# A change to a kernel

A Trainium2 kernel in raw Bass. Each change is traced through the code before it is run; then its result is given, and at the end why.

## The inputs

From the reference program:

~~~python
D_MODEL = 1024
BATCH = 1
SEQ = 512
DEPTH = 1
HEAD_DIM = 128
MIX_WIDTH = D_MODEL
GDN_WIDTH = MIX_WIDTH // 2
RET_WIDTH = MIX_WIDTH - GDN_WIDTH
GDN_HEADS = GDN_WIDTH // HEAD_DIM
RET_HEADS = RET_WIDTH // HEAD_DIM
SHORT_CONV = 4
FFN_CONV = 3
D_FF = ((8 * D_MODEL // 3 + 255) // 256) * 256
CHUNK = 64
RET_ROPE_BASE = 10000.0
EPS = 1e-6
IN_SPLITS = (GDN_WIDTH, GDN_WIDTH, GDN_WIDTH, GDN_WIDTH, GDN_HEADS, GDN_HEADS,
             RET_WIDTH, RET_WIDTH, RET_WIDTH, RET_WIDTH)
IN_COLS = 4 * GDN_WIDTH + 2 * GDN_HEADS + 4 * RET_WIDTH
DEPTH_2 = 2
HEAD_DIM_2 = 64
Q_HEADS = 8
KV_HEADS = 2
GROUP = Q_HEADS // KV_HEADS
ATTN_WIDTH = Q_HEADS * HEAD_DIM_2
KV_WIDTH = KV_HEADS * HEAD_DIM_2
WINDOW = 128
BLOCK = 128
POOL_WIDTH = D_MODEL - ATTN_WIDTH
POOL_WINDOWS = (2, 4, 8, 16)
POOL_GROUPS = len(POOL_WINDOWS)
POOL_GC = POOL_WIDTH // POOL_GROUPS
EVEN_IN = ATTN_WIDTH + 2 * KV_WIDTH + ATTN_WIDTH + POOL_WIDTH + POOL_WIDTH
CONV_WIDTH = D_MODEL
CONV_K = 31
def setup_inputs(seed=0):
    out = dict(first_inputs(seed))
    for name, value in second_inputs(seed + 1).items():
        if name != "x":
            out[name + "_2"] = value
    return out
def setup_inputs(seed=0):
    import zlib
    import numpy as np
    out = dict(_drawn_inputs(seed))
    spreads = {}
    factors = {'gdn_norm_w': 4.504, 'mlp_norm_w': 2.939, 'a_sinks_2': 3.802, 'c_ln_b_2': 4.766}
    for name, (base, spread) in spreads.items():
        noise = np.random.default_rng([zlib.crc32(name.encode()), seed]).standard_normal(out[name].shape)
        drawn = base * np.exp(spread * noise) if base else spread * noise
        out[name] = __import__('jax').numpy.asarray(drawn.astype(out[name].dtype))
    for name, factor in factors.items():
        out[name] = (out[name] * factor).astype(out[name].dtype)
    return out
~~~

## The kernel

This version passes the check below. Parts that the changes do not touch are left out, as marked.

~~~python
import math
from contextlib import ExitStack
import numpy as np
import concourse.bass as bass
from concourse import mybir
P = 128
S = 512
D = 1024
KT = D // P
NB = S // P
H = 4
GW = H * P
# ... lines 13 to 31 left out
MUL, ADD, SUB = ALU.mult, ALU.add, ALU.subtract
# ... lines 33 to 41 left out
U1, U2, U3, U4, U5, U6, U7, U8 = 0, 32, 40, 84, 108, 126, 134, 158
# ... lines 43 to 83 left out
def squares_before(st):
    return 8 * (st if st < 3 else st - 1)
# ... lines 86 to 90 left out
def build(nc, a, const, out):
    ctx = ExitStack()
    with ctx:
# ... lines 94 to 96 left out
        def sem(name):
            return ctx.enter_context(nc.semaphore(name))
        RAW = at("raw", [P, 2, KT, 256], F32, 0)
        WH = at("w_hi", [P, 4, 4, P], F32R, 16384)
        WL = at("w_lo", [P, 4, 4, P], F32R, 24576)
        XA = at("x_a", [P, KT, 2, S], F32R, 32768)
        AR = 65536
        G = 204800
        IDENT = at("ident", [P, P], F32, G)
        ONES = at("ones", [P, P], F32, G + 512)
        RSTD = at("rstd", [P, S], F32, G + 1024)
        ACC = at("acc", [P, S], F32, G + 3072)
# ... lines 109 to 114 left out
        CB = at("const_bias", [P, 4], F32, G + 7232)
# ... lines 116 to 162 left out
        VBETA = SM[:, 1, :]
# ... lines 164 to 173 left out
        RES = at("res", [P, KT, S], F32, AR)
# ... lines 175 to 198 left out
        AS = at("att_small", [P, 8, 8], F32, A3 + 82368)
        SINK = at("sink", [P, QH], F32, A3 + 82624)
        SQ3 = at("sq3", [P, 2, S], F32, A3 + 82656)
        Y = at("y", [P, KT, S], F32, A3 + 57344)
# ... lines 203 to 209 left out
        SQ5 = at("sq5", [P, KT, S], F32, AR + 16384 + 16384)
# ... lines 211 to 216 left out
        REST = at("x_by_token", [P, NB, D], F32, A3)
        YTOK = at("y_by_token", [P, NB, D], F32, A3 + 57344)
        WPOST = at("post_w", [P, D], F32, A3 + 75776)
        PS = ctx.enter_context(nc.psum_tensor("ps", [P, 8, S], F32))
# ... lines 221 to 227 stand in the diff
        OFFSUM = PS[:, 7, :]
        RLN = PS[:, 6, :]
        raw_in = [sem("raw_in0"), sem("raw_in1")]
        w_hi, w_lo = sem("w_hi_ready"), sem("w_lo_ready")
        half_done = sem("half_done")
        bank_free = sem("bank_free")
        op_src, op_hi, op_lo = sem("op_src"), sem("op_hi"), sem("op_lo")
        sq_ready, acc_done = sem("sq_ready"), sem("acc_done")
        sqw_ready, accw_done = sem("weighted_sq_ready"), sem("weighted_acc_done")
        pre0_mean, pre0_rstd = sem("pre0_mean_ready"), sem("pre0_rstd_ready")
        stat_filled, rstd_ready = sem("stat_filled"), sem("rstd_ready")
# ... lines 239 to 266 left out
        rsq_ready, rssq_filled, rr_ready = sem("ret_sq"), sem("ret_ssq_filled"), sem("ret_rstd")
        tok_filled, tokv_ready, tokk_ready = sem("tok_filled"), sem("tok_v_ready"), sem("tok_k_ready")
        ks_filled, vb_corrected = sem("key_state_filled"), sem("values_corrected")
        u_filled, u_ready = sem("u_filled"), sem("u_ready")
# ... lines 271 to 276 stand in the diff
        pt_filled, pt_ready = sem("pt_filled"), sem("pt_ready")
        ov_filled, ov_taken = sem("att_o_filled"), sem("att_o_taken")
        pool_ready, py_filled, py_taken = sem("pooled_ready"), sem("pool_y_filled"), sem("pool_y_taken")
        ff_prod, ff_hi, ff_lo = sem("ff_product"), sem("ff_hi"), sem("ff_lo")
# ... lines 281 to 288 left out
        acc5_ready, dsum_ready, lnsum_filled = sem("pre1_squares_added"), sem("ln_dsum_ready"), sem("ln_sums_filled")
# ... lines 290 to 298 left out
        def vec(name, k=0):
            c = VEC_AT[name] + k
            return VEC[:, c:c + 1]
        @block.sync
        def _(sp):
            def rows(w, r0, n, c0):
                return w[r0:r0 + n * P, bass.ds(c0, 256)].rearrange("(k p) c -> p k c", p=P)
            def free_slot(p):
                sp.wait_ge(w_lo, split_when_free(p))
# ... lines 308 to 362 left out
            with sp.Fori(0, 11) as i:
                for s in range(2):
                    sp.wait_ge(w_lo, i * 8 + 4 * (U3 // 2 + s - 1))
# ... lines 366 to 402 left out
            for p in range(U7 // 2, U7 // 2 + 8):
# ... lines 404 to 409 left out
                if j == 2:
                    sp.wait_ge(op_src, 32)
# ... lines 412 to 449 left out
        def _(gp):
            def split_lo(n, later=0):
                gp.wait_ge(w_hi, later + n + 1)
                nc.gpsimd.tensor_tensor(ring_half(WL, n), raw_half(n), f32(ring_half(WH, n)), SUB) \
                    .then_inc(w_lo, 1)
# ... lines 455 to 457 left out
            nc.gpsimd.memset(ONES[:, :], 1.0).then_inc(ones_ready, 1)
            nc.gpsimd.memset(CB[:, 0:1], EPS).then_inc(ones_ready, 1)
            nc.gpsimd.memset(CB[:, 1:2], EPS * EPS * P).then_inc(ones_ready, 1)
            nc.gpsimd.memset(CB[:, 2:3], 1.0).then_inc(ones_ready, 1)
            for k, hi, lo in ((0, head_hi, head_lo), (2, w_hi, w_lo)):
                for n in range(2):
                    gp.wait_ge(hi, n + 1)
                    nc.gpsimd.tensor_tensor(WL[:, n, k:k + 2, :], RAW[:, 0, k:k + 2, n * P:(n + 1) * P],
                                            f32(WH[:, n, k:k + 2, :]), SUB).then_inc(lo, 1)
# ... lines 467 to 469 left out
            gp.wait_ge(gb_ready, 1)
            gp.wait_ge(c2_in, 80)
# ... lines 472 to 475 left out
            gp.wait_ge(m_ready, 1)
# ... lines 477 to 482 left out
            def tap_parts_made():
                gp.wait_ge(op_hi, 40)
# ... lines 485 to 489 left out
                for r in range(1, 4):
                    gp.wait_ge(tap_parts, 4 + r)
                    nc.gpsimd.tensor_tensor(EYE32[:, :], EYE32[:, :], IDENT[:, 32 * r:32 * r + 32], ADD) \
                        .then_inc(tap_parts, 1)
                gp.wait_ge(tap_rounded, 1)
                nc.gpsimd.tensor_tensor(DCWL[:, 1:32, :], DCW[:, :, :], f32(DCWH[:, 1:32, :]), SUB) \
                    .then_inc(tap_parts, 1)
                gp.wait_ge(tap_parts, 9)
# ... lines 498 to 504 stand in the diff
                    gp.wait_ge(cv_filled, k - 3)
                for part in parts:
                    taps = (DCWH, DCWL)[part]
                    w = TW0[:, part, :, :] if k == 0 else TW[:, k % 4, part, :, :]
# ... lines 509 to 511 left out
                        .then_inc(tapw_ready, 1)
            def add_square(i):
                gp.wait_ge(sq_ready, squares_before(5) + i + 1)
                if i > 1:
# ... lines 516 to 522 stand in the diff
                split_lo(2 * u + 1)
                if u == U6 + 3:
                    tap_parts_made()
                if u in (U6 + 4, U6 + 5):
                    tap_weights(0, parts=(u - U6 - 4,))
                for i in squares_added_at.get(u, ()):
# ... lines 529 to 532 left out
        def _(act):
# ... lines 534 to 538 left out
            def step(ins):
                steps[0] += 1
                ins.then_inc(achain, 1)
                act.wait_ge(achain, steps[0])
            def split_hi(n, i=None):
                p = unit_half(n)[0] // 2
                if n >= UNITS * 2:
                    return
                if n < 4:
                    act.wait_ge(first_in[p], 16)
                elif i is None:
                    act.wait_ge(raw_in[p % 2], 16 * loads_before(p))
                    act.wait_ge(half_done, n - 3)
                else:
                    act.wait_ge(raw_in[p % 2], i * 32 + 16 * loads_before(p))
                    act.wait_ge(half_done, i * 8 + n - 3)
                nc.scalar.activation(ring_half(WH, n), raw_half(n), ACT.Copy).then_inc(w_hi, 1)
# ... lines 556 to 558 left out
            def split_first(u):
                if u not in QUADS and u - 1 not in QUADS and u not in (U1 + 2, U1 + 3, U2 + 2):
                    split_hi(2 * u + 3)
            def split_second(u):
                if u not in QUADS and u + 1 not in QUADS and u not in (U1 + 1, U1 + 2, U2 + 1):
                    split_hi(2 * u + 4)
            def operand_hi(src, dst, scale):
                nc.scalar.activation(dst, src, ACT.Copy, scale=scale).then_inc(op_hi, 1)
            def square(st, k, src, dst):
                if k >= 2:
                    act.wait_ge(acc_done, squares_before(st) + k - 1)
                nc.scalar.activation(dst, src, ACT.Square).then_inc(sq_ready, 1)
# ... lines 571 to 579 stand in the diff
            table(EXP_SET)
            act.wait_ge(par_in, 16)
            act.wait_ge(ones_ready, 4)
            def x_operands(k0):
                for k in (k0, k0 + 1):
                    act.wait_ge(x_in[k], 16)
                    operand_hi(XT[:, k, :], XA[:, k, 0, :], vec("attn_norm_w", k))
            def x_squares(k0):
                for k in (k0, k0 + 1):
                    square(0, k, XT[:, k, :], SC[:, 2 + k % 2, :])
            act.wait_ge(x_in[0], 16)
            operand_hi(XT[:, 0, :], XA[:, 0, 0, :], vec("attn_norm_w", 0))
# ... lines 592 to 598 left out
            for n in range(2):
                nc.scalar.activation(WH[:, n, 2:4, :], RAW[:, 0, 2:4, n * P:(n + 1) * P], ACT.Copy) \
                    .then_inc(w_hi, 1)
# ... lines 602 to 622 left out
            def values(c):
                act.wait_ge(tok_filled, 2 * c + 2)
                for h in range(H):
                    nc.scalar.activation(VB[:, h, :], PS[:, 5, h * P:(h + 1) * P], ACT.Copy,
                                         scale=VBETA[:, 4 * c + h:4 * c + h + 1]).then_inc(tokv_ready, 1)
# ... lines 628 to 636 left out
            def inverse_columns(l):
                s = 1 << l
                for c in range(NB):
# ... lines 640 to 643 left out
                    nc.scalar.activation(t_, ps, ACT.Copy).then_inc(t_taken, 1)
            def output_squares(c, n):
                act.wait_ge(op_src, 4)
# ... lines 647 to 653 left out
            def ret_norm(r):
# ... lines 655 to 658 left out
                nc.scalar.activation(rr, rr, ACT.Exp, scale=-0.5).then_inc(rr_ready, 1)
            def ret_operand(h):
                act.wait_ge(op_src, h + 1)
# ... lines 662 to 830 left out
            def final_rstd():
                table(LN_EXP_SET)
                act.wait_ge(stat_filled, 3)
                step(nc.scalar.activation(RFIN[:, :], PS[:, 7, :], ACT.Ln, bias=CB[:, 0:1], scale=1.0 / D))
                nc.scalar.activation(RFIN[:, :], RFIN[:, :], ACT.Exp, scale=-0.5).then_inc(rstd_ready, 1)
            def pre0_deviation():
                act.wait_ge(pre0_mean, 1)
                step(nc.scalar.activation(RSTD[:, :], ACCW[:, :], ACT.Ln, bias=CB[:, 0:1]))
                nc.scalar.activation(RSTD[:, :], RSTD[:, :], ACT.Exp, scale=-0.5).then_inc(pre0_rstd, 1)
            def probs(j):
                act.wait_ge(sc_ready, j + 1)
                lo = P if j < 2 else 0
                for t in range(4):
                    nc.scalar.activation(SB[:, j % 2, t, lo:256], SB[:, j % 2, t, lo:256], ACT.Exp,
                                         bias=AS[:, 1, t:t + 1], accum_out=AS[:, 2, t:t + 1]) \
                        .then_inc(p_exp, 1)
                nc.scalar.activation(AS[:, 3, 0:4], AS[:, 3, 0:4], ACT.Exp).then_inc(p_exp, 1)
            for u in range(U5, U6):
# ... lines 849 to 857 left out
                if j == 0:
                    act.wait_ge(vt_filled, 1)
                    nc.scalar.activation(VS[:, :, :], PS[:, 7, :].rearrange("p (b d) -> p b d", b=NB),
                                         ACT.Copy).then_inc(vt_ready, 1)
                if 2 <= j <= 9:
                    act.wait_ge(pt_filled, j - 1)
                    lo = 1 if j - 2 < 2 else 0
                    nc.scalar.activation(PTS[:, :, lo:2, :],
                                         PS[:, 6:8, :].rearrange("p b (t w i) -> p (b t) w i", t=2, w=2)
                                         [:, :, lo:2, :], ACT.Copy).then_inc(pt_ready, 1)
                if 1 <= j <= 8:
                    probs(j - 1)
                if 2 <= j <= 9:
                    b, tp = (j - 2) // 2, (j - 2) % 2
                    act.wait_ge(ov_filled, j - 1)
                    nc.scalar.activation(MIXF[:, 2 * tp:2 * tp + 2, b * P:(b + 1) * P],
                                         PS[:, 6, 0:256].rearrange("p (t i) -> p t i", t=2),
                                         ACT.Copy).then_inc(ov_taken, 1)
                if j >= 0:
                    split_second(u)
                if j == 9:
                    act.wait_ge(py_filled, 1)
                    for g in range(4):
                        nc.scalar.activation(PL[:, g, :], MX[:, g, :], ACT.Copy,
                                             scale=vec("pool_scale", g)).then_inc(py_taken, 1)
                    act.wait_ge(bank_free, M5 + 10)
                    nc.scalar.activation(GA[:, :, :], GA[:, :, :], ACT.Silu).then_inc(gate_done, 1)
                if j == 10:
                    for t in range(4):
                        act.wait_ge(op_src, 16 + t + 1)
                        operand_hi(MIXF[:, t, :], XB[:, t, 0, :], 1.0)
                if j >= 9:
                    g = j - 9
                    act.wait_ge(bank_free, M5 + 14 + g + 1)
# ... lines 892 to 894 left out
            act.wait_ge(bank_free, M5 + 18)
            nc.scalar.activation(GB[:, 3, :], GB[:, 3, :], ACT.Silu).then_inc(gate_done, 1)
            for g in range(4):
                act.wait_ge(op_src, 20 + g + 1)
                operand_hi(MIXF[:, 4 + g, :], XB[:, 4 + g, 0, :], 1.0)
            split_hi(2 * U6 + 4)
            split_hi(2 * U6 + 5)
            for u in range(U6, U7):
                splits(u)
                k = u - U6
                if k == 1:
                    nc.scalar.activation(DCWH[:, 1:32, :], DCW[:, :, :], ACT.Copy).then_inc(tap_rounded, 1)
                if k >= 1:
                    act.wait_ge(bank_free, M6 + k)
                    square(4, k - 1, Y[:, k - 1, :], SQ3[:, (k - 1) % 2, :])
            table(LN_EXP_SET)
            act.wait_ge(half_done, 2 * U7)
            square(4, KT - 1, PS[:, (M6 + KT - 1) % 4, :], SQ3[:, 1, :])
# ... lines 913 to 927 stand in the diff
                nc.scalar.activation(b, b, ACT.Sigmoid).then_inc(sig_done, 1)
                act.wait_ge(glu_ready, k + 1)
                act.wait_ge(tap_parts, 9)
                if k >= 2:
                    act.wait_ge(cv_filled, k - 1)
                nc.scalar.activation(GH[:, k % 2, HEAD:], GLU[:, k % 2, :], ACT.Copy).then_inc(g_hi, 1)
            def gate_silu(n):
                act.wait_ge(bank_free, m7(n) + 1)
                nc.scalar.activation(GT3[:, n - 16, :], GT3[:, n - 16, :], ACT.Silu).then_inc(gate_done, 1)
            def last_phase(k):
                act.wait_ge(cv_filled, k + 1)
                for r in range(4):
                    nc.scalar.activation(CV[32 * r:32 * r + 32, k, :], PS[96:128, 4 + r, :], ACT.Copy) \
                        .then_inc(cv_copied, 1)
            def ln_square(k):
# ... lines 943 to 945 left out
                nc.scalar.activation(LSQ[:, k % 2, :], CV[:, k, :], ACT.Square).then_inc(lsq_ready, 1)
            def ln_tile(k):
                act.wait_ge(ln_in, k + 1)
                nc.scalar.activation(CV[:, k, :], CV[:, k, :], ACT.Silu, bias=vec("ln_b", k),
                                     scale=vec("ln_g", k)).then_inc(ln_done, 1)
            def ln_operand(k):
                act.wait_ge(op_src, 32 + k + 1)
                operand_hi(CV[:, k, :], XB[:, k, 0, :], 1.0)
            for n in range(24):
                u = U7 + n
# ... lines 956 to 962 stand in the diff
                        gated(n // 2 - 1)
                    if n - 1 >= 16:
                        gate_silu(n - 1)
                if n >= 2:
                    split_hi(2 * u + 4)
# ... lines 968 to 971 left out
                if n == 21:
                    table(LN_EXP_SET)
                    act.wait_ge(var_ready, 1)
                    step(nc.scalar.activation(LOGVAR, ACC[:, :], ACT.Ln, bias=CB[:, 0:1]))
                    nc.scalar.activation(RLN, LOGVAR, ACT.Exp, scale=-0.5).then_inc(rstd_ready, 1)
# ... lines 977 to 986 left out
            def x_by_token(k):
                act.wait_ge(rest_filled, k + 1)
                nc.scalar.activation(REST[:, :, k * P:(k + 1) * P],
                                     PS[:, REST_BANK[k], :].rearrange("p (b f) -> p b f", b=NB),
                                     ACT.Copy).then_inc(rest_taken, 1)
# ... lines 992 to 1001 left out
            def square_by_token(g, b):
                if b < NB - 1:
                    act.wait_ge(y_done, 3 * g + b + 1)
                else:
                    act.wait_ge(half_done, 2 * U8 + 8 * (g + 1))
# ... lines 1007 to 1010 left out
            def deviation(b):
                act.wait_ge(yss_ready, 1)
                act.wait_ge(ysq_done, NB + b + 1)
                nc.scalar.activation(AS[:, 2, b:b + 1], AS[:, 0, 4 + b:5 + b], ACT.Sqrt, bias=AS[:, 1, b:b + 1],
                                     scale=1.0 / D).then_inc(ysd_ready, 1)
# ... lines 1016 to 1030 left out
        def _(dve):
# ... lines 1032 to 1034 left out
            def step(ins):
                steps[0] += 1
                ins.then_inc(dchain, 1)
                dve.wait_ge(dchain, steps[0] if late[0] is None else late[0] + steps[0])
            def tile_done(u):
                dve.wait_ge(half_done, halves_when_done(u))
            def operand_lo(f, src, dst_lo, dst_hi, scale=1.0):
                dve.wait_ge(op_hi, f + 1)
                v.scalar_tensor_tensor(out=dst_lo, in0=src, scalar=scale, in1=f32(dst_hi), op0=MUL, op1=SUB) \
                    .then_inc(op_lo, 1)
            def accumulate(st, k, sq):
                n = squares_before(st) + k
                dve.wait_ge(sq_ready, n + 1)
                if k == 0:
                    v.tensor_copy(ACC[:, :], sq).then_inc(acc_done, 1)
                else:
                    dve.wait_ge(acc_done, n)
                    v.tensor_tensor(ACC[:, :], ACC[:, :], sq, ADD).then_inc(acc_done, 1)
# ... lines 1053 to 1373 left out
            for k in range(KT):
                tile_done(U4 + 6 * (k // 2) + 4 + k % 2)
                v.tensor_tensor(RES[:, k, :], PS[:, (M4 + k) % 4, :], RES[:, k, :], ADD).then_inc(bank_free, 1)
# ... lines 1377 to 1381 left out
                else:
                    dve.wait_ge(accw_done, k)
                    v.tensor_tensor(ACCW[:, :], ACCW[:, :], SQW[:, k % 2, :], ADD).then_inc(accw_done, 1)
            step(v.memset(UPD[:, :, 0:16], 0.0))
            dve.wait_ge(stat_filled, 4)
# ... lines 1387 to 1391 left out
            v.tensor_tensor(RSTD[:, :], RSTD[:, :], RFIN[:, :], MUL).then_inc(rstd_ready, 1)
            for k in range(KT):
                v.scalar_tensor_tensor(out=RES[:, k, :], in0=RES[:, k, :], scalar=vec("final_norm_w", k),
                                       in1=RFIN[:, :], op0=MUL, op1=MUL).then_inc(op_src, 1)
# ... lines 1396 to 1428 left out
            for u in range(U5, U6):
# ... lines 1430 to 1439 left out
                v.tensor_tensor(dst, bank, RSTD[:, :], MUL).then_inc(bank_free, 1)
                if j == 7:
                    normalize(j)
                if 10 <= n < 14:
                    dve.wait_ge(bank_free, M5 + n + 1)
# ... lines 1445 to 1447 left out
                if n == 16:
                    dve.wait_ge(ov_taken, 8)
                    dve.wait_ge(gate_done, 3)
                    for t in range(4):
                        v.tensor_tensor(MIXF[:, t, :], MIXF[:, t, :], GA[:, t, :], MUL).then_inc(op_src, 1)
                    for t in range(4):
                        operand_lo(32 + t, MIXF[:, t, :], XB[:, t, 1, :], XB[:, t, 0, :])
            dve.wait_ge(py_taken, 4)
            for g in range(5):
                if g < 4:
                    dve.wait_ge(gate_done, 4 + g)
# ... lines 1459 to 1482 stand in the diff
                tile_done(U6 + k)
                if k == KT - 1:
                    dve.wait_ge(sq_ready, squares_before(5))
                v.tensor_copy(Y[:, k, :], PS[:, (M6 + k) % 4, :]).then_inc(bank_free, 1)
# ... lines 1487 to 1492 stand in the diff
                t = ABUF[:, n % 4, :] if n < 16 else GT3[:, n - 16, :]
                v.tensor_tensor(t, PS[:, m7(n) % 4, :], RSTD[:, :], MUL).then_inc(bank_free, 1)
            def glu(k):
                dve.wait_ge(bank_free, m7(2 * k) + 1)
# ... lines 1497 to 1525 left out
            def center(k):
                dve.wait_ge(dchain, steps[0])
                dve.wait_ge(cv_ready, k + 1)
                v.scalar_tensor_tensor(out=CV[:, k, :], in0=CV[:, k, :], scalar=vec("dw_b", k), in1=MEAN,
                                       op0=ADD, op1=SUB).then_inc(centered, 1)
# ... lines 1531 to 1537 left out
            def add_ln_square(k):
# ... lines 1539 to 1541 left out
                v.tensor_tensor(SSUM, LSQ[:, 0, :] if k == 1 else SSUM, LSQ[:, k % 2, :], ADD).then_inc(lsq_added, 1)
            def ln_statistics():
# ... lines 1544 to 1549 left out
                v.tensor_scalar(ACC[:, :], ACC[:, :], 0.0, None, ALU.max).then_inc(var_ready, 1)
# ... lines 1551 to 1556 left out
            def ln_gated(k):
                dve.wait_ge(ln_done, k + 1)
                dve.wait_ge(gate_done, 7 + k + 1)
                v.tensor_tensor(CV[:, k, :], CV[:, k, :], GT3[:, k, :], MUL).then_inc(op_src, 1)
            def ln_low(k):
                dve.wait_ge(op_src, 32 + k + 1)
                operand_lo(48 + k, CV[:, k, :], XB[:, k, 1, :], XB[:, k, 0, :])
            for n in range(24):
# ... lines 1565 to 1567 left out
                if n in CONV_AFTER:
# ... lines 1569 to 1573 left out
                    elif k == 1:
                        dve.wait_ge(cv_ready, 2)
                        v.scalar_tensor_tensor(out=ACC[:, :], in0=CV[:, 1, :], scalar=vec("dw_b", 1),
                                               in1=ACC[:, :], op0=ADD, op1=ADD).then_inc(shift_sum, 1)
                    elif k == 2:
                        dve.wait_ge(shift_filled, 1)
                        v.tensor_scalar(MEAN, PS[:, (M7 + SHIFT_AFTER + 1) % 4, :], 1.0 / (2 * P), None, MUL) \
                            .then_inc(bank_free, 1)
                        dve.wait_ge(bank_free, M7 + SHIFT_AFTER + 2)
# ... lines 1583 to 1622 left out
            def weighted(g, b):
                dve.wait_ge(ysq_done, 4 * g + b + 1)
                v.tensor_tensor(YTOK[:, b, g * 512:(g + 1) * 512], PS[:, (M8 + b) % 4, :],
                                WPOST[:, g * 512:(g + 1) * 512], MUL).then_inc(bank_free, 1)
            for b in range(NB):
                weighted(0, b)
            v.tensor_scalar(AS[:, 1, 0:NB], AS[:, 0, 0:NB], 1.0 / D, EPS, MUL, ADD).then_inc(yss_ready, 1)
            dve.wait_ge(rest_taken, KT)
            for b in range(NB):
# ... lines 1632 to 1635 left out
                dve.wait_ge(bank_free, M8 + 4 + b + 1)
                for g in (1, 0):
                    y = YTOK[:, b, g * 512:(g + 1) * 512]
                    v.scalar_tensor_tensor(out=y, in0=y, scalar=AS[:, 3, b:b + 1],
                                           in1=REST[:, b, g * 512:(g + 1) * 512],
                                           op0=MUL, op1=ADD).then_inc(ot_ready, 1)
        @block.tensor
        def _(pe):
            mm, tr = nc.tensor.matmul, nc.tensor.transpose
            def operand(f):
                pe.wait_ge(op_hi, f + 1)
                pe.wait_ge(op_lo, f + 1)
            def three(out, w_hi_, w_lo_, x_hi_, x_lo_, first, last):
                mm(out, w_hi_, x_hi_, start=first, stop=False)
                mm(out, w_hi_, x_lo_, start=False, stop=False)
                return mm(out, w_lo_, x_hi_, start=False, stop=last)
            def half_unit(n, out, X, k0, kn, first, last, fill=None, later=None, midst=None):
                for s_ in (w_hi, w_lo):
                    pe.wait_ge(s_, n + 1 if later is None else later + (n + 1))
                for k in range(kn):
                    if k == 2 and midst is not None:
                        midst()
                    if fill is not None:
                        operand(8 * fill + k0 + k)
                    ins = three(out, WH[:, n % 4, k, :], WL[:, n % 4, k, :],
                                X[:, k0 + k, 0, :], X[:, k0 + k, 1, :],
                                first and k == 0, last and k == kn - 1)
                ins.then_inc(half_done, 1)
            def deltanet_ssq():
                pe.wait_ge(tokk_ready, 4)
                pe.wait_ge(tokv_ready, 16)
                pe.wait_ge(o_ready, 4)
# ... lines 1668 to 1693 stand in the diff
                        stat(midway)
                    if fill is not None:
                        operand(8 * fill + k0 + k)
                    for j in (j0, j0 + 1):
                        n = 2 * q + k0 + j
                        if k == 0:
                            if k0 == 0 and m >= 4:
                                pe.wait_ge(bank_free, m + j - 3)
                            pe.wait_ge(head_hi if n < 2 else w_hi, n + 1)
                            pe.wait_ge(head_lo if n < 2 else w_lo, n + 1)
                        if k == 2 and n < 2:
                            pe.wait_ge(w_hi, n + 1)
                            pe.wait_ge(w_lo, n + 1)
                        ins = three(PS[:, (m + j) % 4, :], WH[:, n % 4, k, :], WL[:, n % 4, k, :],
                                    X[:, k0 + k, 0, :], X[:, k0 + k, 1, :], k0 + k == 0, k0 + k == KT - 1)
                        if k == 3:
                            ins.then_inc(half_done, 1)
            def unit(u, m, X, fill=None, later=None, mlater=None, midway=None, between=None, third=None):
                for q in QUADS:
                    if 0 <= u - q < 4:
                        if u == U1:
                            two_units(q, m, X, 0, 0, fill)
                            two_units(q, m, X, 0, 2)
                            two_units(q, m, X, 4, 0, fill)
                            two_units(q, m, X, 4, 2, midway=midway)
# ... lines 1719 to 1726 stand in the diff
                            for j in range(4):
                                if m >= 4:
                                    pe.wait_ge(bank_free, m + j - 3)
                                half_unit(2 * q + j, PS[:, (m + j) % 4, :], X, 0, 4, True, False,
                                          fill if j == 0 else None)
                                if j == 0 and u == U2:
                                    deltanet_ssq()
                        if q == U2:
                            if u == q:
                                two_units(q, m, X, 4, 0, fill)
                                two_units(q, m, X, 4, 2)
# ... lines 1738 to 1741 left out
                if m >= 4:
                    pe.wait_ge(bank_free, m - 3 if mlater is None else mlater + (m - 3))
# ... lines 1744 to 1748 left out
            def wide_half(n, X, fill=None, last_of=None):
# ... lines 1750 to 1757 left out
                for b in range(NB):
                    if k == 0:
                        pe.wait_ge(bank_free, m + b - 3)
# ... lines 1761 to 1764 left out
                ins.then_inc(half_done, 1)
            def last_blocks(n0):
                for b in range(NB):
                    for k in range(4, KT):
                        n = n0 + k
                        if b == 0:
                            pe.wait_ge(w_hi, n + 1)
                            pe.wait_ge(w_lo, n + 1)
                        w, wl = (r[:, n % 4, :, :].rearrange("p t c -> p (t c)") for r in (WH, WL))
                        xh, xl = (XB[:, k, q, b * P:(b + 1) * P] for q in range(2))
                        ins = three(PS[:, (M8 + 4 + b) % 4, :], xh, xl, w, wl, False, k == KT - 1)
                        if b == NB - 1:
                            ins.then_inc(half_done, 1)
                        elif k == KT - 1:
                            ins.then_inc(y_done, 1)
            def stat(st):
                pe.wait_ge(acc_done, squares_before(st) + 8)
                mm(PS[:, 7, :], ONES[:, :], ACC[:, :], start=True, stop=True).then_inc(stat_filled, 1)
            def attention_stat():
                pe.wait_ge(acc_done, squares_before(4) + 7)
                mm(PS[:, 7, :], ONES[:, :], ACC[:, :], start=True, stop=False)
# ... lines 1786 to 1793 stand in the diff
                mm(PS[:, 6, :], ONES[:, :], ACCW[:, :], start=True, stop=True).then_inc(stat_filled, 1)
            def rstd_columns(n):
                pe.wait_ge(rstd_ready, n)
                for b in range(NB):
                    ins = mm(PS[:, 6, b:b + 1], RSTD[0:1, b * P:(b + 1) * P], ONES[0:1, 0:1],
# ... lines 1799 to 1801 left out
            for _ in range(16):
                mm(PS[:, 7, 0:P], ONES[:, :], ONES[:, :], start=True, stop=True)
# ... lines 1804 to 2035 left out
            with pe.Fori(0, 2) as i:
                for j in range(12):
                    g, t, o = j // 2 % 3, j % 2, j // 6
                    m = M4 + 2 * o + t
                    if g == 0:
                        pe.wait_ge(bank_free, i * 4 + (m - 3))
# ... lines 2042 to 2080 left out
            def attend(j):
                if j == 0:
                    pe.wait_ge(bank_free, M5 + 6)
# ... lines 2084 to 2091 left out
            for u in range(U5, U6):
# ... lines 2093 to 2099 left out
                if j == 9:
# ... lines 2101 to 2103 left out
                    for g in range(4):
                        ins = mm(PS[:, 4 + g, :], PW[:, g, :], PL[:, g, :], start=True, stop=True)
                    ins.then_inc(py_filled, 1)
            for k in range(KT):
# ... lines 2108 to 2114 stand in the diff
                pe.wait_ge(g_lo, k + 1)
                pe.wait_ge(tapw_ready, 2 * k + 2)
                if k >= 1:
# ... lines 2118 to 2123 stand in the diff
                            p = slice(32 * r, 32 * r + 32)
                            first, last = j == 0 and part == 0 and g is GH, j == TAP_STEPS - 1 and part == 1
                            w = TW0[p, part, j, :] if k == 0 else TW[p, k % 4, part, j, :]
                            ins = mm(PS[:, 4 + r, :], w,
                                     g[p, k % 2, TAP_PHASES * j:TAP_PHASES * j + S], start=first, stop=last)
                ins.then_inc(cv_filled, 1)
            def shift_mean():
                pe.wait_ge(bank_free, M7 + SHIFT_AFTER + 1 - 3)
                pe.wait_ge(shift_sum, 1)
                mm(PS[:, (M7 + SHIFT_AFTER + 1) % 4, :], ONES[:, :], ACC[:, :], start=True, stop=True) \
                    .then_inc(shift_filled, 1)
            def ln_sums():
                pe.wait_ge(cv_ready, KT)
                pe.wait_ge(dsum_ready, 1)
                mm(PS[:, 7, :], ONES[:, :], DSUM, start=True, stop=True).then_inc(lnsum_filled, 1)
                pe.wait_ge(lsq_added, KT - 1)
                mm(PS[:, 6, :], ONES[:, :], SSUM, start=True, stop=True).then_inc(lnsum_filled, 1)
# ... lines 2141 to 2236 left out
~~~

## The check

Each version is built for the chip and then run in the instruction-level simulator with its race detector on. The run must end, and the outputs must be finite and agree with the reference within bounds. A version can fail by a data race, a semaphore race, a deadlock, NaN or inf, wrong values, a read of memory that it has not written, or a refusal by the build. The simulator fills memory that was never written with NaN and refuses most reads of bytes that still belong to an earlier tile.

## Change 1, to the kernel above

~~~diff
--- before.py
+++ after.py
@@ -221,7 +221,9 @@
         MX = PS[:, 4:8, :]
         MEAN = CT[:, 0, :]
         RPOST = PS[:, 6, :]
-        YT = (PS[:, 5, :], PS[:, 7, :])
+        YT = [PS[:, b, :] for b in (5, 7, 5, 7, 5, 7, 5, 4)]
+        IN_PSUM = 5
+        PRE1_STAT = PS[:, 6, :]
         DSUM = SQ3[:, 0, :]
         SSUM = SQ3[:, 1, :]
         LOGVAR = LSQ[:, 0, :]
@@ -271,6 +273,7 @@
         qd_ready = sem("qd_ready")
         so_filled, o_ready, s_ready = sem("so_filled"), sem("gdn_o_ready"), sem("state_ready")
         gate_done, head_gated = sem("gate_silu"), sem("head_gated")
+        res_copied = sem("late_residual_copied")
         ff_conv, ff_silu = sem("ff_conv"), sem("ff_silu")
         sc_filled, sc_ready, p_exp, p_ready = (sem("scores_filled"), sem("scores_max"),
                                                sem("probs_exp"), sem("probs_ready"))
@@ -498,7 +501,7 @@
             def tap_weights(k, parts=(0, 1)):
                 if k == 1:
                     gp.wait_ge(half_done, 2 * U7)
-                    gp.wait_ge(acc5_ready, KT - 1)
+                    gp.wait_ge(acc5_ready, KT - 2)
                 if k == 2:
                     gp.wait_ge(stat_filled, 6)
                 if k >= 5:
@@ -516,7 +519,7 @@
                     gp.wait_ge(acc5_ready, i - 1)
                 nc.gpsimd.tensor_tensor(ACC[:, :], SQ5[:, 0, :] if i == 1 else ACC[:, :], SQ5[:, i, :], ADD) \
                     .then_inc(acc5_ready, 1)
-            squares_added_at = {U7 + 1: (1, 2, 3), U7 + 3: (4, 5, 6, 7)}
+            squares_added_at = {U7 + 1: (1, 2, 3), U7 + 3: (4, 5)}
             tap_weights_at = {U7 + 4: 1, U7 + 5: 2, U7 + 6: 3, U7 + 7: 4, U7 + 9: 5, U7 + 11: 6, U7 + 13: 7}
             for u in range(U4, UNITS):
                 split_lo(2 * u)
@@ -571,9 +574,9 @@
             def stat(st):
                 table(LN_EXP_SET)
                 rstd(st)
-            def rstd(st, out=RSTD[:, :]):
+            def rstd(st, out=RSTD[:, :], summed=PS[:, 7, :]):
                 act.wait_ge(stat_filled, st + 1)
-                step(nc.scalar.activation(RSTD[:, :], PS[:, 7, :], ACT.Ln, bias=CB[:, 0:1], scale=1.0 / D))
+                step(nc.scalar.activation(RSTD[:, :], summed, ACT.Ln, bias=CB[:, 0:1], scale=1.0 / D))
                 nc.scalar.activation(out, RSTD[:, :], ACT.Exp, scale=-0.5).then_inc(rstd_ready, 1)
             for k in range(2):
                 nc.scalar.dma_start(XT[:, k, :], a["x"][:, k, :]).then_inc(x_in[k], 16)
@@ -913,15 +916,33 @@
             split_hi(2 * U7 + 2)
             rstd(4, out=RPOST)
             split_hi(2 * U7 + 3)
-            for k in range(KT):
-                if k == 5:
-                    for j in range(4, 7):
-                        split_hi(2 * U7 + j)
-                if k == 6:
-                    split_hi(2 * U7 + 7)
+            def res_now(k):
+                return RES[:, k, :] if k < IN_PSUM else YT[k]
+            def pre1_operand(k):
                 act.wait_ge(op_src, 24 + k + 1)
-                operand_hi(RES[:, k, :], XA[:, k, 0, :], vec("pre1", k))
-                nc.scalar.activation(SQ5[:, k, :], RES[:, k, :], ACT.Square).then_inc(sq_ready, 1)
+                operand_hi(res_now(k), XA[:, k, 0, :], vec("pre1", k))
+            def pre1_square(k):
+                if k >= IN_PSUM:
+                    act.wait_ge(op_lo, 40 + k + 1)
+                nc.scalar.activation(SQ5[:, k, :], res_now(k), ACT.Square).then_inc(sq_ready, 1)
+            for k in range(4):
+                pre1_operand(k)
+                pre1_square(k)
+            pre1_operand(4)
+            split_hi(2 * U7 + 4)
+            split_hi(2 * U7 + 5)
+            pre1_operand(5)
+            split_hi(2 * U7 + 6)
+            split_hi(2 * U7 + 7)
+            pre1_operand(6)
+            pre1_square(4)
+            pre1_square(5)
+            pre1_operand(7)
+            pre1_square(6)
+            pre1_square(7)
+            for k in range(IN_PSUM, KT):
+                nc.scalar.activation(RES[:, k, :], YT[k], ACT.Copy).then_inc(res_copied, 1)
+            rstd(5, summed=PRE1_STAT)
             def gated(k):
                 act.wait_ge(bank_free, m7(2 * k + 1) + 1)
                 b = ABUF[:, (2 * k + 1) % 4, :]
@@ -956,7 +977,6 @@
                 if n >= 3:
                     split_hi(2 * u + 3)
                 if n == 3:
-                    stat(5)
                     gated(0)
                 if n >= 4:
                     if n - 1 < 16 and n % 2 == 0:
@@ -1459,24 +1479,32 @@
                     v.tensor_tensor(MIXF[:, 4 + g, :], PL[:, g, :], GB[:, g, :], MUL).then_inc(op_src, 1)
                 if g >= 1:
                     operand_lo(36 + g - 1, MIXF[:, 3 + g, :], XB[:, 3 + g, 1, :], XB[:, 3 + g, 0, :])
+            def add_last_squares():
+                dve.wait_ge(sq_ready, squares_before(5) + KT)
+                step(v.tensor_tensor(SQ5[:, 6, :], SQ5[:, 6, :], SQ5[:, 7, :], ADD))
+                dve.wait_ge(acc5_ready, 5)
+                v.tensor_tensor(ACC[:, :], ACC[:, :], SQ5[:, 6, :], ADD).then_inc(acc5_ready, 1)
             def post(st, name, f, yt):
                 dve.wait_ge(rstd_ready, st + 1)
                 made = {}
                 def scaled_tile(k):
                     if k >= 2:
                         dve.wait_ge(op_src, 24 + k - 1)
-                    v.scalar_tensor_tensor(out=yt[k % 2], in0=Y[:, k, :], scalar=vec(name, k),
+                    if k == KT - 1:
+                        dve.wait_ge(half_done, 2 * U7 + 1)
+                    v.scalar_tensor_tensor(out=yt[k], in0=Y[:, k, :], scalar=vec(name, k),
                                            in1=RPOST, op0=MUL, op1=MUL).then_inc(dchain, 1)
                     steps[0] += 1
                     made[k] = steps[0]
                 scaled_tile(0)
                 for k in range(KT):
                     dve.wait_ge(dchain, made[k])
-                    v.tensor_tensor(RES[:, k, :], yt[k % 2], RES[:, k, :], ADD).then_inc(op_src, 1)
+                    x = RES[:, k, :] if k < IN_PSUM else yt[k]
+                    v.tensor_tensor(x, yt[k], RES[:, k, :], ADD).then_inc(op_src, 1)
                     if k < KT - 1:
                         scaled_tile(k + 1)
                     dve.wait_ge(op_src, 24 + k + 1)
-                    operand_lo(f + k, RES[:, k, :], XA[:, k, 1, :], XA[:, k, 0, :], vec("pre1", k))
+                    operand_lo(f + k, x, XA[:, k, 1, :], XA[:, k, 0, :], vec("pre1", k))
             for k in range(KT):
                 if k == KT - 1:
                     accumulate(4, k - 1, SQ3[:, (k - 1) % 2, :])
@@ -1487,6 +1515,7 @@
                 if 1 <= k < KT - 1:
                     accumulate(4, k - 1, SQ3[:, (k - 1) % 2, :])
             post(4, "post0", 40, YT)
+            add_last_squares()
             dve.wait_ge(rstd_ready, 6)
             def evict(n):
                 tile_done(U7 + n)
@@ -1668,26 +1697,39 @@
                 pe.wait_ge(osq_added, 2)
                 for h in range(H):
                     mm(PS[:, 4 + h, :], ONES[:, :], QSQ[:, h, :], start=True, stop=True).then_inc(rssq_filled, 1)
-            def four_halves(m, X, fill, k0):
-                for k in range(2):
-                    operand(8 * fill + k0 + k)
+            def four_first_halves(m, X, fill):
+                for k in range(3):
+                    pe.wait_ge(op_hi, 8 * fill + k + 1)
                     for j in range(4):
                         if k == 0:
-                            if k0 == 0:
-                                pe.wait_ge(bank_free, m + j - 3)
-                            pe.wait_ge(w_hi, 2 * U7 + k0 + j + 1)
-                            pe.wait_ge(w_lo, 2 * U7 + k0 + j + 1)
-                        three(PS[:, (m + j) % 4, :], WH[:, j, k, :], WL[:, j, k, :],
-                              X[:, k0 + k, 0, :], X[:, k0 + k, 1, :], k0 + k == 0, False)
+                            pe.wait_ge(bank_free, m + j - 3)
+                            pe.wait_ge(w_hi, 2 * U7 + j + 1)
+                            pe.wait_ge(w_lo, 2 * U7 + j + 1)
+                        out = PS[:, (m + j) % 4, :]
+                        mm(out, WH[:, j, k, :], X[:, k, 0, :], start=k == 0, stop=False)
+                        mm(out, WL[:, j, k, :], X[:, k, 0, :], start=False, stop=False)
+                    pe.wait_ge(op_lo, 8 * fill + k + 1)
+                    for j in range(4):
+                        mm(PS[:, (m + j) % 4, :], WH[:, j, k, :], X[:, k, 1, :], start=False, stop=False)
+                operand(8 * fill + 3)
                 for j in range(4):
-                    if k0 == 4 and j == 3:
-                        pre1_stat()
-                    for k in range(2, 4):
-                        if j == 0:
-                            operand(8 * fill + k0 + k)
-                        ins = three(PS[:, (m + j) % 4, :], WH[:, j, k, :], WL[:, j, k, :],
-                                    X[:, k0 + k, 0, :], X[:, k0 + k, 1, :], False, k0 + k == KT - 1)
-                    ins.then_inc(half_done, 1)
+                    three(PS[:, (m + j) % 4, :], WH[:, j, 3, :], WL[:, j, 3, :],
+                          X[:, 3, 0, :], X[:, 3, 1, :], False, False).then_inc(half_done, 1)
+            def four_second_halves(m, X, fill):
+                for k0 in (0, 2):
+                    for j in range(4):
+                        if k0 == 0:
+                            pe.wait_ge(w_hi, 2 * U7 + 4 + j + 1)
+                            pe.wait_ge(w_lo, 2 * U7 + 4 + j + 1)
+                        elif j == 2:
+                            pre1_stat()
+                        for k in (k0, k0 + 1):
+                            if j == 0:
+                                operand(8 * fill + 4 + k)
+                            ins = three(PS[:, (m + j) % 4, :], WH[:, j, k, :], WL[:, j, k, :],
+                                        X[:, 4 + k, 0, :], X[:, 4 + k, 1, :], False, k == 3)
+                        if k0 == 2:
+                            ins.then_inc(half_done, 1)
             def two_units(q, m, X, k0, j0, fill=None, midway=None):
                 for k in range(4):
                     if k == 0 and midway is not None:
@@ -1719,8 +1761,8 @@
                         if q == U1:
                             return
                         if u == U7:
-                            four_halves(m, X, fill, 0)
-                            four_halves(m, X, fill, 4)
+                            four_first_halves(m, X, fill)
+                            four_second_halves(m, X, fill)
                         if q == U7:
                             return
                         if u == q:
@@ -1786,8 +1828,8 @@
                 pe.wait_ge(sq_ready, squares_before(5))
                 mm(PS[:, 7, :], ONES[:, :], SQ3[:, 1, :], start=False, stop=True).then_inc(stat_filled, 1)
             def pre1_stat():
-                pe.wait_ge(acc5_ready, KT - 1)
-                mm(PS[:, 7, :], ONES[:, :], ACC[:, :], start=True, stop=True).then_inc(stat_filled, 1)
+                pe.wait_ge(acc5_ready, KT - 2)
+                mm(PRE1_STAT, ONES[:, :], ACC[:, :], start=True, stop=True).then_inc(stat_filled, 1)
             def final_stats():
                 stat(2)
                 pe.wait_ge(accw_done, KT)
@@ -2108,7 +2150,7 @@
                 unit(U6 + k, M6 + k, XB, fill=4 if k == 0 else None)
             pe.wait_ge(py_taken, 4)
             attention_stat()
-            for _ in range(22):
+            for _ in range(17):
                 mm(PS[:, 4, 0:P], ONES[:, :], ONES[:, :], start=True, stop=True)
             def conv_part(k):
                 pe.wait_ge(g_hi, k + 1)
@@ -2118,6 +2160,7 @@
                     pe.wait_ge(cv_ready, k)
                 else:
                     pe.wait_ge(rstd_ready, 6)
+                    pe.wait_ge(res_copied, KT - IN_PSUM)
                 for j in range(TAP_STEPS):
                     for part, g in ((0, GH), (0, GL), (1, GH)):
                         for r in range(4):
~~~

### Trace

1. Hunks in order.
 - `YT` becomes eight entries, banks 5,7,5,7,5,7,5,4. `IN_PSUM = 5`. `PRE1_STAT` is bank 6, the bank of `RPOST`.
 - New semaphore `res_copied`.
 - GpSimd: `tap_weights(1)` waits `acc5_ready` for 6 instead of 7, and the squares added at U7+3 shrink to (4, 5).
 - ACT: `rstd` takes `summed`. The pre1 loop is reordered, tiles 5 to 7 are read from PSUM, three copies to `RES` are added, and `rstd(5)` moves ahead of the n loop. `stat(5)` leaves n == 3.
 - DVE: `add_last_squares`, a new wait on `half_done` in `scaled_tile(7)`, and sums of tiles 5 to 7 kept in `yt[k]`.
 - PE: `four_halves` splits into first and second halves. `pre1_stat` writes bank 6 and waits for 6. There are 17 fillers instead of 22, and the first convolution also waits `res_copied`.

2. Square counts. GpSimd's i = 1 adds SQ5[0] and SQ5[1], and i = 2..5 follow, so it makes 5 increments. Each waits `acc5_ready` for i-1. DVE waits `acc5_ready, 5`, adds SQ5[6] (already holding 6+7) and makes increment 6. Is a square lost or doubled? Tiles 0..5 come from GpSimd and 6+7 from DVE, each once. The thresholds `KT - 2` = 6 match. Two engines increment, but DVE's increment follows its wait for 5, so 6 has only one meaning.

3. Could ACC or SQ5 race? `add_last_squares` waits `sq_ready` for 32+8 = 40, so SQ5[6] and SQ5[7] are written. `step` makes the in-place sum complete before it is read, a wait the Trainium skill's VectorE page requires even on one engine. `tap_weights(1)` waits for 6, which comes after DVE's last read of SQ5. ACC is handed over by `acc5_ready, 5`.

4. Bank reuse in `post`.
 - k=0: bank 5. k=1: bank 7, whose attention statistic ACT read before `rstd_ready` 5.
 - k=4: bank 5, with wait `op_src` 27, so tile 2's sum is finished.
 - k=5: bank 7, wait 28, tile 3 finished.
 - k=6: bank 5, wait 29. Tile 4's sum went to RES, so bank 5 is free.
 - k=7: bank 4, waits 30 and `half_done` 2*U7+1.
 Is bank 4 still being filled by the 17 dummy matmuls? They precede unit U7 on PE, and the TensorE page states that matmuls complete in program order, so a U7 half increment covers them. The ACT reads of MX there were closed by `py_taken`, 4. Tiles 5, 6 and 7 stay in banks 7, 5 and 4, and nothing in `post` overwrites them afterwards.

5. ACT against DVE on one bank, which the PSUM page calls an error even for two reads.
 - Tile 5, bank 7: DVE's sum gives `op_src` 30, then ACT's operand gives `op_hi` 46, then DVE's `operand_lo` gives `op_lo` 46, then ACT's square waits `op_lo` 46.
 - While ACT reads bank 7, DVE's `scaled_tile(6)` touches banks 6 and 5. Tile 6's sum cannot start before `operand_lo(45)`.
 - Tile 6, bank 5: beside ACT's operand, DVE runs `scaled_tile(7)` on banks 6 and 4. The square waits `op_lo` 47.
 - Tile 7, bank 4: the square waits `op_lo` 48. The copies come after it on ACT, and DVE has no PSUM access until `rstd_ready` 6.
 No pair meets.

6. Operand legality. `scaled_tile` reads Y in SBUF and RPOST in PSUM. The sum reads yt in PSUM and RES in SBUF. `operand_lo` reads x in PSUM and XA in SBUF. Each has one PSUM tensor input, and PSUM writes are fp32. `add_last_squares` is all SBUF. GpSimd touches only SQ5 and ACC.

7. Bank 6 shared by RPOST and `PRE1_STAT`. The last reader of RPOST is `scaled_tile(7)`, and DVE waits `dchain, made[7]` before tile 7's sum. Increment 6 of `acc5_ready` follows, and PE waits for it before the start=True matmul. ACT then reads after `stat_filled` 6. `conv_part(0)` writes banks 4 to 7 only after `rstd_ready` 6 and `res_copied` 3, so bank 6 and the three copied tiles have been read out.

8. RES[5..7] hold old values until the copies. Those copies follow DVE's reads, through `op_src` 30..32. The rest of the tile users are PSUM readers named above. The later transposes of RES lie in omitted PE lines. PE passes `res_copied` at the first convolution, so anything after that is ordered. The order of those omitted lines is not shown.

9. PE sums. In first halves, for k = 0..2 each j gets WH·hi and WL·hi, then WH·lo after `op_lo`; k = 3 uses `three`. start is true only at k=0's first matmul, each j in its own bank. Second halves: k0=0 gives k=0,1 and k0=2 gives k=2,3 over X[4+k], stop at k=3. All 24 products per output tile are present. `half_done` rises 4+4 as before. `split_hi(2*U7+4+j)` waits `half_done` 2*U7+1+j, so weight slot j is overwritten after its last first-half use.

10. Deadlock, ACT in order. Operands 0..4 need `op_src` 25..29. DVE reaches 29 needing only `op_hi` up to 44. `split_hi(2*U7+4)` needs `half_done` 2*U7+1, which needs `op_lo` 44, given before sum 4, and `w_lo` 2*U7+4, which GpSimd makes before its adds of 1, 2, 3. Operand 5 lets DVE produce 31. `scaled_tile(7)` needs only 2*U7+1, already met. The splits of 6 and 7 need first-half increments 3 and 4, which need no later tile. Operand 6, square 5, operand 7, squares 6 and 7 each wait on something already released, and square 4 on nothing.

11. Does the early `rstd(5)` block itself? `pre1_stat` needs `w_hi` and `w_lo` 2*U7+8, operands up to 47, and `acc5_ready` 6. All ACT work for them stands before `rstd(5)`. GpSimd splits 2*U7+6 and 7 before squares 4 and 5, and its wait for 6 comes later, at `tap_weights(1)`; DVE supplies the 6. DVE waits for `rstd_ready` 6 only after that. `split_hi(2*U7+8)` comes after and is not needed by it. No cycle closes.

12. Removing `stat(5)` drops a `table(LN_EXP_SET)`. The same set was chosen before `square(4, KT - 1, ...)`, and the printed calls between are Copy, Square, Ln and Exp. Sigmoid still follows `rstd(5)` as it followed `stat(5)`. RSTD was already scratch for `rstd(4)`.

13. The riskiest new access is ACT's second read of a PSUM tile next to DVE's, closed by `act.wait_ge(op_lo, 40 + k + 1)`; the reuse of bank 6 is closed by `acc5_ready` 6. No fault was found in the printed lines, so the version should pass. The residual doubt is in omitted readers of RES.

Verdict before the run: it passes the check (chance of passing: 88 in 100).

### Result

The version passed the check. It also gave the right result on a Trainium2 chip.

## Why change 1 passed

A near version failed with a data race:

~~~text
PsumBankConflict: PSUM bank conflict (core 0): DVE READ(ps) and the earlier Activation READ(ps) both use PSUM bank 4, partitions 0-31, and nothing orders them: the earlier instruction is Activation instruction #587 and engine DVE is only synchronized with Activation instructions through #582.
Prior Instruction I-2212 : ACT Activation out=[dt.float32@res_98_set+3584:[[4096, 128], [1, 512]]] in=[dt.float32@ps_set+2048:[[4096, 128], [1, 512]], 0, 1, 0] func=ActivationFunctionType.Copy  update:S[late_residual_copied]++1
[cut]
~~~

From that version to this one:

~~~diff
--- before.py
+++ after.py
@@ -923,4 +923,6 @@
                 operand_hi(res_now(k), XA[:, k, 0, :], vec("pre1", k))
             def pre1_square(k):
+                if k >= IN_PSUM:
+                    act.wait_ge(op_lo, 40 + k + 1)
                 nc.scalar.activation(SQ5[:, k, :], res_now(k), ACT.Square).then_inc(sq_ready, 1)
             for k in range(4):
~~~

Tiles 5 to 7 stay in PSUM as `yt[k]`, so ACT reads each bank several times while DVE's `operand_lo` also reads it. The PSUM page makes two engines reading one bank × quadrant at once a collision, reads against reads included.

For tile 7 in bank 4, `operand_lo(47, ...)` waits `op_hi` 48, given by ACT's operand. Square 7 and the last `RES` copy follow on ACT. `act.wait_ge(op_lo, 40 + k + 1)` makes square 7 wait for `op_lo` 48, which DVE gives when that read completes. The copy has no wait of its own; it stands behind the square in ACT's in-order queue, so the same line covers it.

The near version lacks exactly those two lines. Its message names the Copy from `ps_set+2048` (4 × 512, bank 4) to `res_98_set+3584` (7 × 512, tile 7), Activation #587. DVE is synchronized through #582. Operand 7 at #582, squares 6 and 7, then copies 5, 6 and 7 give #587, so the DVE read is likely `operand_lo` of tile 7; its id is cut. The rule comes from the message and the PSUM page.

The trace in hindsight. The forecast was right. Step 5 decided it: it ran banks 7, 5 and 4 through operand, `operand_lo` and square with `op_lo` 46, 47 and 48, and placed the copies behind the square on ACT. Step 13 named that wait as guarding the riskiest access, and the near version failed with just that wait removed. Step 8 rested on left-out readers of `RES`, and step 12 covered only printed calls. The simulator pass settles the doubt of step 8 for its race rules, and the chip run gave right values.

To carry over. When a change keeps a tile in PSUM so that ACT and DVE both read it, check that every later ACT read, the copies without their own wait included, follows a wait on completion of DVE's read of that bank.
